# A change to a kernel

A Trainium2 kernel in raw Bass. Each change is traced through the code before it is run; then its result is given, and at the end why.

## The inputs

From the reference program:

~~~python
D_MODEL = 1024
BATCH = 1
SEQ = 512
DEPTH = 1
CHUNK = 64
N_LEFT_CHUNKS = 8
BAND = (N_LEFT_CHUNKS + 1) * CHUNK
D_MIX = D_MODEL
D_ATTN = D_MIX // 2
HEAD_DIM = 64
N_HEADS = D_ATTN // HEAD_DIM
D_POOL = D_MIX - D_ATTN
POOL_WINDOWS = (2, 4, 8, 16)
N_POOL_GROUPS = len(POOL_WINDOWS)
POOL_GROUP_DIM = D_POOL // N_POOL_GROUPS
REL_CLIP = 128
N_REL = 2 * REL_CLIP + 1
D_FF = 2816
D_IN = 3 * D_ATTN + D_POOL
EPS = 1e-6
NEG_INF = -1e30
N_DIFF_HEADS = 4
DIFF_HEAD_DIM = 64
DIFF_V_DIM = 2 * DIFF_HEAD_DIM
DIFF_WIDTH = N_DIFF_HEADS * DIFF_V_DIM
N_MLSTM_HEADS = 4
MLSTM_QK_DIM = 64
MLSTM_V_DIM = 128
MLSTM_WIDTH = N_MLSTM_HEADS * MLSTM_V_DIM
MIX_WIDTH = DIFF_WIDTH + MLSTM_WIDTH
CONV_WIDTH = 4
Q_BLOCK = 128
D_FF_2 = 4 * D_MODEL
ROPE_THETA = 10000.0
IN_WIDTH = sum(IN_SIZES)
IN_OFFSETS = tuple(int(o) for o in np.cumsum(IN_SIZES)[:-1])
CONV_CH = 2 * N_MLSTM_HEADS * MLSTM_QK_DIM
_drawn_inputs = setup_inputs
def setup_inputs(seed=0):
    out = dict(first_inputs(seed))
    for name, value in second_inputs(seed + 1).items():
        if name != "x":
            out[name + "_2"] = value
    return out
def setup_inputs(seed=0):
    import zlib
    import numpy as np
    out = dict(_drawn_inputs(seed))
    spreads = {}
    factors = {'q_norm': 4.405, 'k_norm': 4.821, 'conv_b_2': 8.0, 'b_igate_2': 8.0, 'lambda_k2_2': 6.17}
    for name, (base, spread) in spreads.items():
        noise = np.random.default_rng([zlib.crc32(name.encode()), seed]).standard_normal(out[name].shape)
        drawn = base * np.exp(spread * noise) if base else spread * noise
        out[name] = __import__('jax').numpy.asarray(drawn.astype(out[name].dtype))
    for name, factor in factors.items():
        out[name] = (out[name] * factor).astype(out[name].dtype)
    return out
~~~

## The kernel

This version passes the check below. Parts that the changes do not touch are left out, as marked.

~~~python
from contextlib import ExitStack
import numpy as np
import concourse.bass as bass
from concourse import mybir
ALU = mybir.AluOpType
ACT = mybir.ActivationFunctionType
F32 = mybir.dt.float32
F32R = mybir.dt.float32r
P = 128
S = 512
TT = S // P
D = 1024
DT = D // P
# ... lines 14 to 30 left out
C_IDENT, C_FLIP, C_SWAP, C_HSUM, C_ONES, C_MASKT, C_CAUSAL = (128 * i for i in range(7))
# ... lines 32 to 36 left out
def shape_constants():
    c = np.zeros((P, C_ALL + 2 * S), np.float32)
    p = np.arange(P)
    c[:, C_IDENT:C_IDENT + P] = np.eye(P)
    c[p, C_FLIP + P - 1 - p] = -1.0
    partner = np.where(p % 64 < 32, p + 32, p - 32)
# ... lines 43 to 48 left out
    c[:, C_MASKT:C_MASKT + P] = np.where(p[:, None] > p[None, :], -BIG, 0.0)
    c[:, C_CAUSAL:C_CAUSAL + P] = np.where(p[None, :] > p[:, None], BIG, 0.0)
# ... lines 51 to 56 left out
    c[:, C_ALL + S:] = np.sin(ang) * np.where(p % 64 < 32, -1.0, 1.0)[:, None]
# ... lines 58 to 69 left out
BLK, NBLK = numbered([
# ... lines 71 to 73 left out
    ("gate", 1), ("dqk", 8), ("dv", 4), ("mqk", 4), ("mv", 4), ("mo", 4), ("out2", 8),
    ("f3_up0", HALF), ("f3_dn0", 2 * DT), ("f3_up1", HALF), ("f3_dn1", 2 * DT)])
RES, NRES = numbered([
# ... lines 77 to 79 left out
    ("gate", 1), ("dqk", 8), ("dv", 4), ("mqk", 4), ("mv", 4), ("mo", 4), ("out2", 8),
    ("f3_up0", HALF), ("f3_dn0", DT), ("f3_up1", HALF), ("f3_dn1", DT)])
HID, NHID = numbered([("f1_up0", HALF), ("f1_up1", FT - HALF), ("f2_up0", HALF), ("f2_up1", FT - HALF),
                      ("f3_up0", HALF), ("f3_up1", HALF)])
GEN, _ = numbered([("f1", 8), ("m1", 8), ("f2", 8), ("m2", 8), ("f3", 32)])
X_NEW, _ = numbered([("input", 8), ("f2", 8), ("post", 4)])
X_ORDER = (0, 1, 6, 7, 3, 2, 4, 5)
X_TURNED, _ = numbered([("input", 8), ("m2", 8)])
TOKEN_SQ, _ = numbered([("input", 4), ("mix", 8), ("x", 4), ("out", 8)])
TOKEN_STD, _ = numbered([("mix", 4), ("out", 4)])
F3_ORDER = (0, 4, 1, 5, 2, 6, 3, 7)
SQ, _ = numbered([("m1", 8), ("f2", 8), ("m2", 16)])
SPREAD, _ = numbered([("f1", 1), ("m1", 1), ("f2", 1), ("m2", 1)])
NORM = {n: i for i, n in enumerate(["m1", "f2", "m2"])}
GAINS = ["ffn1_norm", "mix_norm", "ffn2_norm", "final_norm", "norm_mix_pre_2", "norm_mlp_pre_2"]
def build(nc, t):
    with ExitStack() as ctx:
        def sb(name, shape, dt=F32, stack=ctx):
            return stack.enter_context(nc.sbuf_tensor(name, shape, dt))
        def sem(name):
            return ctx.enter_context(nc.semaphore(name))
        with ExitStack() as s:
            x = sb("x", [P, DT, S], F32, s)
        x_low = sb("x_low", [P, DT, S], F32R)
        part = []
        over = []
        for r in range(3):
            with ExitStack() as s:
                over.append(sb(f"region{r}_f32", [P, 16, S], F32, s))
            part.append(sb(f"region{r}", [P, 16 if r < 2 else 18, S], F32R))
        w_raw, w_low = [], []
        for r in range(RING):
            with ExitStack() as s:
                w_raw.append(sb(f"w_raw{r}", [P, 1024], F32, s))
            w_low.append(sb(f"w_low{r}", [P, 1024], F32R))
        w_high = [sb(f"w_high{r}", [P, 1024], F32R) for r in range(RING)]
        const = sb("const", [P, C_ALL])
        gains = sb("gains", [P, len(GAINS), DT])
        ones_r = sb("ones_r", [P, P], F32R)
        rstd = sb("rstd", [P, S])
        sq = sb("sq", [P, 2, S])
        sq_sum = sb("sq_sum", [P, 2, S])
        std_col = sb("std_col", [P, 2 * TT])
        r_col = sb("r_col", [P, 4 * TT])
        eps_col = sb("eps_col", [P, 1])
        head_std = sb("head_std", [P, TT * 2 * HEADS])
        head_rstd = sb("head_rstd", [P, TT * 2 * HEADS])
# ... lines 127 to 133 stand in the diff
        out_std = sb("out_std", [P, TT])
        out_r = sb("out_r", [P, TT])
        qk_gain = sb("qk_gain", [P, 2])
        pool_gain = sb("pool_gain", [P, 4])
        far = sb("far", [HEADS, 1])
        conv_w = sb("conv_w", [P, CONV, 4])
        conv_b = sb("conv_b", [P, 4])
        gate_b = sb("gate_b", [P, 2])
        lam_in = sb("lam_in", [P, 4])
        lam_pr = sb("lam_pr", [P, 2])
        lam_ex = sb("lam_ex", [P, 2])
        neg_lam = sb("neg_lam", [P, 1])
        diff_gain = sb("diff_gain", [P, 1])
        mlstm_gain = sb("mlstm_gain", [P, MH])
        rel_rows = sb("rel_rows", [HEADS, N_REL])
        rel_back = sb("rel_back", [HEADS, REL_ROW])
        with ExitStack() as s:
            ff_z = sb("ff_z", [P, 2, S], F32, s)
            ff_t = sb("ff_t", [P, 2, S], F32, s)
            with ExitStack() as s2:
                ff_u = sb("ff_u", [P, 2, S], F32, s2)
                ff_s = sb("ff_s", [P, 2, S], F32, s2)
                y_tmp = sb("y_tmp", [P, 2, S], F32, s2)
            with ExitStack() as s2:
# ... lines 158 to 189 left out
                d_s = sb("d_s", [P, 2, S], F32, s2)
                d_p = sb("d_p", [P, 6, S], F32, s2)
                d_mask = sq_sum[:, 0, :]
                d_min = sb("d_min", [P, 32], F32, s2)
                d_sum = sb("d_sum", [P, 32], F32, s2)
                d_rec = sb("d_rec", [P, 32], F32, s2)
                d_lam = sb("d_lam", [P, 16], F32, s2)
                c_acc = sb("c_acc", [P, 4, S], F32, s2)
            with ExitStack() as s2:
                m_e = sb("m_e", [P, 3, S], F32, s2)
                m_dm = sb("m_dm", [P, 2, TT, P], F32, s2)
                m_num = sb("m_num", [P, MH, 2, 2 * MV], F32, s2)
                m_tok = sb("m_tok", [P, 2, TT, P], F32, s2)
                m_sqs = sq[:].rearrange("p a (b n) -> p (a b) n", n=P)
                m_full = m_e
                d_full = m_tok[:].rearrange("p a b n -> p a (b n)")
        x_tok = over[2][:, 0:8, :].rearrange("p a b -> p (a b)").rearrange("p (t d) -> p t d", t=TT)
        qk_raw = over[2][:, 8:16, :]
        by_token = lambda a: a.rearrange("p a b -> p (a b)").rearrange("p (t d) -> p t d", t=TT)
        mixed = by_token(over[2][:, 0:8, :])
        x_turn = by_token(over[2][:, 8:16, :])
        x_rows = by_token(x[:, 0:8, :])
        post_row = const[:, C_COS:C_COS + D]
        square_row = sq[:].rearrange("p a b -> p (a b)")
# ... lines 214 to 219 stand in the diff
            return over[1][:, (8 if c else 0) + t, :]
        def f3_in(k):
            return (part[1][:, k, :], part[1][:, 8 + k, :]) if k < 4 else (f3_rest[:, k - 4, :], f3_rest[:, k, :])
        def out2_bank(c, t):
            return bank[(6, 7, 1, 0)[t] if c else t]
        def f3_bank(c, t):
            return bank[(RES["f3_dn0"] + t) % BANKS if c else 4 + t]
        o_diff = over[1][:, 4:8, :]
        mqk_raw = x[:, 0:4, :]
        gate_o = x[:, 0:4, :]
        mv_raw = x[:, 4:8, :]
        plain = over[2][:, 8:13, :].rearrange("p a b -> p (a b)").rearrange("p (b n) -> p b n", n=P)
        def pool_bank(j):
            return bank[3 + j]
        def plain_unit(c, q):
            first, step = (15 - 5 * q, 6) if c else (q + 1, 5)
            return plain[:, first:first + step * q + 1:step, :]
        def plain_keys(c, k, q0=None, q1=TT):
            first = (5 * (3 - k) if c else 6 * k + 1) - k
            return plain[:, first + (k if q0 is None else q0):first + q1, :].rearrange("p b n -> p (b n)")
        mv_plain = over[2][:].rearrange("p a b -> p (a b)")[:, 0:TT * MH * MV].rearrange("p (k h c) -> p k h c", k=TT, h=MH)
        def weight_of(u):
            return over[2][:, 8 + u % WSLOTS, 0:S - u % TT * P]
        def num_bank(h, j):
            return (6, 7, 1)[(2 * h + j // 2) % 3]
        bank = [ctx.enter_context(nc.psum_tensor(f"bank{i}", [P, S], F32)) for i in range(8)]
        landed = [sem(f"landed{r}") for r in range(RING)]
        x_in = [sem(f"x_in{c}") for c in range(4)]
        ident_in, const_in = sem("ident_in"), sem("const_in")
        small_in, rel_in = sem("small_in"), sem("rel_in")
        bias_in = [sem(f"bias_in{n}") for n in range(4)]
        rel_padded, rel_stored, rel_repeated, bias_cleared = sem("rel_padded"), sem("rel_stored"), sem("rel_repeated"), sem("bias_cleared")
        consts_made, small_made = sem("consts_made"), sem("small_made")
        w_hi, w_lo, w_used = sem("w_hi"), sem("w_lo"), sem("w_used")
        acc_ready, acc_free = sem("acc_ready"), sem("acc_free")
        x_new, xt_hi, xt_lo = sem("x_new"), sem("xt_hi"), sem("xt_lo")
        sq_ready, sq_added = sem("sq_ready"), sem("sq_added")
        stat_ready, std_ready, rcol_ready, recip_ready = sem("stat_ready"), sem("std_ready"), sem("rcol_ready"), sem("recip_ready")
        bc_ready, rstd_ready = sem("bc_ready"), sem("rstd_ready")
        z_ready, s_ready, t_ready, hid_hi, hid_done = sem("z_ready"), sem("s_ready"), sem("t_ready"), sem("hid_hi"), sem("hid_done")
        ev_hi = sem("ev_hi")
        v1 = sem("dve_step")
        pool_step = sem("pool_step")
        gate_in, gain_in, lam_made, lam_summed = sem("gate_in"), sem("gain_in"), sem("lam_products_ready"), sem("lam_summed")
        pads_zero = sem("pads_zero")
# ... lines 265 to 271 stand in the diff
                                       "w_up_2", "w_down_2")}
        w_dram = {n: a.rearrange("(k p) n -> p k n", p=P) for n, a in w_dram.items()}
        CI = lambda c, n=P, rows=P: const[0:rows, c:c + n]
        def split3(pe, out, a_hi, a_lo, b_hi, b_lo, start, stop, new_block=False):
            mm = pe.matmul(out, a_hi, b_hi, start=start, stop=False)
            if new_block:
                mm.then_inc(w_used, 1)
            pe.matmul(out, a_hi, b_lo, start=False, stop=False)
            return pe.matmul(out, a_lo, b_hi, start=False, stop=stop)
        def free_bank(pe, r, it=None, step=0):
            n = r - BANKS + 1
            if it is not None:
                pe.wait_ge(acc_free, it * step + n)
            elif n > 0:
                pe.wait_ge(acc_free, n)
        def block_ready(pe, b, it=None, step=0):
            pe.wait_ge(w_lo, b + 1 if it is None else it * step + (b + 1))
        def block_parts(b, it):
            if it is None and any(0 <= b - BLK[n] < DT for n in ("f1_dn1", "f2_dn1")) and b != BLK["gate"] - RING:
                return [lambda a: a[:, (8 - (FT - HALF)) * P:]]
            if it is None and b == BLK["poolw"]:
                return [lambda a: a[:, 0:4 * P]]
            if it is None and b == BLK["gate"]:
                return [lambda a, c=c: a[:].rearrange("p (k n) -> p k n", n=P)[:, :, c:c + MH] for c in (0, 32)]
            return [lambda a: a[:]]
# ... lines 297 to 348 left out
        x_returned = [sem(f"x_returned{c}") for c in range(4)]
# ... lines 350 to 385 left out
        def _(sp):
# ... lines 387 to 425 left out
            sp_half(sp, "out2", "w_out_2", 0, 0, 4)
            sp.wait_ge(e_biased, 8 * DH)
            sp.dma_start(out_row, row("norm_mlp_post_2")).then_inc(rows_in, 16)
            sp_half(sp, "out2", "w_out_2", 1, 0, 4)
            sp_up(sp, "f3_up0", ("w_up_2",), 0, HALF)
# ... lines 431 to 435 left out
            for i in range(2 * TT):
                t_, c = i // 2, 1 - i % 2
                sp.wait_ge(y_final, i + 1)
                sp.dma_start(t["out"][0][t_ * P:(t_ + 1) * P, c * S:(c + 1) * S],
                             x_rows[:, t_, c * S:(c + 1) * S]).then_inc(out_stored, 16)
# ... lines 441 to 443 left out
        def _(act):
# ... lines 445 to 570 left out
            def ffn(f, hid):
# ... lines 572 to 574 left out
                def each(n):
                    if f == 1 and n == 0:
                        act.wait_ge(small_in, 16 * len(SMALL))
                        act.wait_ge(const_in, 16)
                        act.copy(ones_r[:], CI(C_ONES)).then_inc(ev_hi, 1)
# ... lines 580 to 582 left out
                    else:
                        act.activation(x[:, n, :], y_tmp[:, n % 2, :], ACT.Identity, scale=gains[:, 3, n:n + 1]).then_inc(x_new, 1)
                        act.wait_ge(x_new, X_NEW["f2"] + n + 1)
# ... lines 586 to 698 left out
            act.wait_ge(x_new, X_NEW["f2"] + DT)
# ... lines 700 to 829 left out
                    gate_tanh(u // 4 - 1)
                if u >= 5 and u % 2 == 1 and (u - 5) // 2 < 2 * MH:
                    m_squares(*divmod((u - 5) // 2, 2))
            act.wait_ge(m_var, 1)
            act.activation(m_dn[:], m_dn[:], ACT.Sqrt).then_inc(m_std, 1)
            for h in range(MH):
                act.wait_ge(m_norm, h + 1)
                act.activation(part[0][:, h, :], m_full[:, h % 2, :], ACT.Identity, scale=mlstm_gain[:, h:h + 1]).then_inc(m_hi, 1)
                if h == 1:
                    split_hi(BLK["out2"] + 1 + AHEAD)
            for t_ in range(TT):
                act.dma_start(x_rows[:, t_, :], x_spill[:, t_, :]).then_inc(x_returned[t_], 16)
            def mix_square(c, t_):
                act.wait_ge(acc_ready, RES["out2"] + TT * c + t_ + 1)
                if c or t_ >= 2:
                    act.wait_ge(token_sq, TOKEN_SQ["mix"] + TT * c + t_ - 1)
                act.activation(sq[:, t_ % 2, :], out2_bank(c, t_)[:], ACT.Square, scale=float(D) ** -0.5,
                               accum_out=mix_ss[:, c, t_:t_ + 1]).then_inc(token_sq, 1)
            def mix_deviation(t_):
                act.wait_ge(token_sq, TOKEN_SQ["mix"] + TT + t_ + 1)
                act.wait_ge(q_ready, 1)
                act.activation(mix_std[:, t_:t_ + 1], mix_ss[:, 1, t_:t_ + 1], ACT.Sqrt, bias=mix_ss[:, 0, t_:t_ + 1]).then_inc(token_std, 1)
            def mix_hi(t_):
                for i, n in enumerate(F3_ORDER):
                    if i == 0:
# ... lines 855 to 861 stand in the diff
                act.wait_ge(token_sq, TOKEN_SQ["x"] + t_)
                act.activation(square_row, x_rows[:, t_, :], ACT.Square, scale=float(D) ** -0.5,
                               accum_out=pre_ss[:, t_:t_ + 1]).then_inc(token_sq, 1)
            for j in range(3):
                split_hi(BLK["out2"] + 4 + j)
            for t_ in range(TT):
                mix_square(0, t_)
            split_hi(BLK["out2"] + 7)
            for t_ in range(2):
                mix_square(1, t_)
                mix_deviation(t_)
            mix_hi(0)
            split_hi(BLK["f3_up0"])
            mix_hi(1)
            mix_square(1, 2)
            mix_deviation(2)
            mix_square(1, 3)
            mix_deviation(3)
            mix_hi(2)
            split_hi(BLK["f3_up0"] + 1)
            mix_hi(3)
            def x_square_at(j):
                if j < TT:
                    x_square(j)
            def f3_splits(name, c, extra=None):
                for j in range(8):
                    split_hi(BLK[name] + 8 * c + j + AHEAD)
                    if extra is not None:
                        extra(j)
            up("f3_up0", part[0], False, lambda: None)
            for c in range(2):
                f3_splits("f3_dn0", c, x_square_at if c == 0 else None)
            up("f3_up1", part[0], False)
            def out_square(c, t_):
                act.wait_ge(o_sum, TT * c + t_ + 1)
                act.wait_ge(token_sq, TOKEN_SQ["out"] + max(TT * c + t_ - 1, 0))
                act.activation(sq[:, t_ % 2, :], f3_half(t_, c), ACT.Square, scale=float(D) ** -0.5,
                               accum_out=out_ss[:, c, t_:t_ + 1]).then_inc(token_sq, 1)
            f3_splits("f3_dn1", 0)
            for j in range(2):
                split_hi(BLK["f3_dn1"] + 8 + j + AHEAD)
            for t_ in range(TT):
                out_square(0, t_)
            for j in range(2, 6):
                split_hi(BLK["f3_dn1"] + 8 + j + AHEAD)
            act.wait_ge(q_ready, 3)
            for t_ in range(TT):
                out_square(1, t_)
# ... lines 910 to 913 left out
        def _(dve):
# ... lines 915 to 919 left out
            def split_lo(b, it=None, step=0):
                if it is None:
                    if b >= NBLK:
                        return
                    dve.wait_ge(w_hi, b + 1)
                else:
                    dve.wait_ge(w_hi, it * step + (b + 1))
                for piece in block_parts(b, it):
                    last = dve.tensor_tensor(piece(w_low[b % RING]), piece(w_raw[b % RING]), piece(w_high[b % RING]).bitcast(F32),
                                             ALU.subtract)
                last.then_inc(w_lo, 1)
# ... lines 931 to 933 left out
            def residual_lo(gen, n, g, dst):
                dve.wait_ge(xt_hi, GEN[gen] + n + 1)
                dve.scalar_tensor_tensor(dst[:, 8 + n, :], x[:, n, :], gains[:, g, n:n + 1], dst[:, n, :].bitcast(F32),
                                         ALU.mult, ALU.subtract).then_inc(xt_lo, 1)
            def norm(name):
# ... lines 939 to 942 left out
                if name == "f1":
                    split_lo(3)
                dve.wait_ge(rstd_ready, SPREAD[name] + 1)
            def up(name, dst, gated, head=None):
                per = 2 if gated else 4
                tiles = FT - HALF if (gated and name.endswith("1")) else HALF
                def turn(it):
                    for j in range(per):
# ... lines 951 to 953 left out
                        def nxt(q):
                            b = BLK[name] + q + AHEAD
                            split_lo(b) if it is None else split_lo(b, it, RING)
# ... lines 957 to 984 left out
            def down(name, blocks, each, late=None):
                for n in range(DT):
                    r = RES[name] + n
                    b = BLK[name] + n * blocks + AHEAD
                    if blocks == 2:
                        split_lo(b)
                    acc = result(r)
                    each(n, acc)
                    split_lo(b + blocks - 1)
                    if late is not None:
                        late(n)
            def add_half(n, acc):
                dve.scalar_tensor_tensor(x[:, n, :], acc[:], 0.5, x[:, n, :], ALU.mult, ALU.add).then_inc(acc_free, 1)
            def x_keep(n):
                dve.tensor_copy(x[:, n, :], x_bank(n)[:]).then_inc(x_new, 1)
            dve.memset(eps_col[:], EPS).then_inc(consts_made, 1)
            dve.memset(r_col[:], 0.0).then_inc(consts_made, 1)
            for n in range(DT):
                dve.wait_ge(xt_hi, GEN["f1"] + n + 1)
                dve.scalar_tensor_tensor(part[0][:, 8 + n, :], x_bank(n)[:], gains[:, 0, n:n + 1], part[0][:, n, :].bitcast(F32),
                                         ALU.mult, ALU.subtract).then_inc(xt_lo, 1)
                if n == 1:
                    split_lo(0)
                if n < 2:
                    x_keep(n)
            split_lo(1)
            for n in X_ORDER[2:]:
                x_keep(n)
            split_lo(2)
# ... lines 1014 to 1035 left out
            def lam_finish():
                dve.wait_ge(ev_hi, 3)
                link(dve.tensor_tensor(neg_lam[:], lam_ex[:, 1:2], lam_ex[:, 0:1], ALU.subtract))
                link(dve.tensor_scalar(neg_lam[:], neg_lam[:], -LAM_INIT, None, ALU.add))
            def ffn(f, hid):
# ... lines 1041 to 1050 left out
                def two(n, acc):
                    dve.scalar_tensor_tensor(y_tmp[:, n % 2, :], acc[:], 0.5, x[:, n, :], ALU.mult, ALU.add).then_inc(acc_free, 1)
# ... lines 1053 to 1056 left out
            split_lo(BLK["qk"] + AHEAD)
# ... lines 1058 to 1062 left out
            for i in range(8):
                acc = result(RES["qk"] + i)
                dve.tensor_tensor(qk_raw[:, i, :], acc[:], rstd[:], ALU.mult).then_inc(acc_free, 1)
                if i > 0:
                    split_lo(BLK["qk"] + i + AHEAD)
            lam_finish()
            dve.tensor_copy(head_rows[:], const[:, C_HROW:C_HROW + S]).then_inc(select_made, 1)
            split_lo(BLK["v"] + AHEAD)
            dve.wait_ge(h_std, 1)
            dve.reciprocal(head_rstd[:], head_std[:]).then_inc(h_rec, 1)
            split_lo(BLK["v"] + 1 + AHEAD)
# ... lines 1074 to 1076 left out
            for i in range(8):
                if i in (2, 4):
                    split_lo(BLK["v"] + 1 + i // 2 + AHEAD)
# ... lines 1080 to 1085 left out
            def a_min_of(u):
# ... lines 1087 to 1093 left out
                dve.tensor_tensor_reduce(out=a_s[:, u % 2, 0:n], in0=bank[4 + u % 2][:, 0:n],
                                         in1=bias[:, h % 4, S - n:S], scale=1.0, scalar=3e38, op0=ALU.add,
# ... lines 1096 to 1123 left out
            for w in range(2 * HEADS):
# ... lines 1125 to 1141 left out
                if w in (1, 4, 8, 12):
                    split_lo(BLK["u"] + (1, 4, 8, 12).index(w) + AHEAD)
# ... lines 1144 to 1159 left out
            split_lo(BLK["poolw"] + AHEAD)
            pool_out_lo(3)
            a_pair_lo(3)
            for n in range(DT):
                acc = result(RES["out1"] + n)
                dve.tensor_tensor(x[:, n, :], acc[:], x[:, n, :], ALU.add).then_inc(acc_free, 1)
                residual_lo("f2", n, 2, part[0])
                split_lo(BLK["out1"] + n + AHEAD)
            ffn(2, part[1])
            split_lo(BLK["gate"] + AHEAD)
            split_lo(BLK["dqk"] + AHEAD)
# ... lines 1171 to 1186 left out
            link(dve.tensor_scalar(scan[:, 0, :], f_raw, gate_b[0:MH, 1:2], 0.0, ALU.add, ALU.min))
            logf, f_sum, a_row, m_row = scan[:, 0, :], scan[:, 1, :], scan[:, 2, :], scan[:, 0, :]
            def gate_rows(part_):
                if part_ == 0:
# ... lines 1191 to 1193 left out
                    link(dve.tensor_tensor_scan(f_sum, logf, const[0:MH, C_SEL4:C_SEL4 + S], 0.0, ALU.add, ALU.min))
                if part_ == 1:
                    link(dve.scalar_tensor_tensor(a_row, i_raw, gate_b[0:MH, 0:1], f_sum, ALU.add, ALU.subtract))
# ... lines 1197 to 1200 left out
                if part_ == 3:
                    dve.tensor_tensor(f_sum, f_sum, m_row, ALU.add).then_inc(g_rows, 1)
# ... lines 1203 to 1207 left out
            def rope_sum(i):
# ... lines 1209 to 1211 left out
                dve.tensor_tensor(over[1][:, i, :], rope_c[:, i % 2, :], rope_s[:, i % 2, :], ALU.add).then_inc(r_full, 1)
            for i in range(8):
                if i > 0:
                    split_lo(BLK["dqk"] + i + AHEAD)
# ... lines 1216 to 1219 left out
            for i in range(6, 8):
                rope_sum(i)
                split_lo(BLK["dv"] + i - 6 + AHEAD)
            split_lo(BLK["dv"] + 2 + AHEAD)
            dve.wait_ge(g_turn, 1)
            dve.tensor_copy(gate_col[:].rearrange("p r t h -> p (r t h)"), bank[5][:, 0:2 * TT * MH]).then_inc(g_cols, 1)
            split_lo(BLK["dv"] + 3 + AHEAD)
            link(dve.memset(d_mask[:, 0:S - P], 0.0))
            link(dve.tensor_copy(d_mask[:, S - P:], CI(C_CAUSAL)))
            def d_min_of(u):
# ... lines 1230 to 1233 left out
                dve.tensor_tensor_reduce(out=d_s[:, u % 2, 0:n], in0=bank[4 + u % 2][:, 0:n],
                                         in1=d_mask[:, S - n:S], scale=1.0, scalar=3e38, op0=ALU.add,
                                         op1=ALU.min, accum_out=d_min[:, u:u + 1]).then_inc(e_biased, 1)
            def d_combine(w):
# ... lines 1238 to 1243 left out
                dve.scalar_tensor_tensor(p0, p1, d_lam[:, w % 16:w % 16 + 1], p0, ALU.mult, ALU.add).then_inc(e_prob, 1)
            def convolve(i):
                o, y = c_acc[:, i, :], mqk_raw[:, i, :]
                link(dve.tensor_scalar(o, y, conv_w[:, CONV - 1, i:i + 1], conv_b[:, i:i + 1], ALU.mult, ALU.add))
                for back in range(1, CONV):
                    ins = dve.scalar_tensor_tensor(o[:, back:], y[:, 0:S - back], conv_w[:, CONV - 1 - back, i:i + 1], o[:, back:], ALU.mult, ALU.add)
# ... lines 1250 to 1252 left out
            def m_diag_of(h):
# ... lines 1254 to 1256 left out
                dve.tensor_tensor(m_dm[:, h % 2, :, :], bank[0][:].rearrange("p (k n) -> p k n", n=P),
                                  const[:, C_MASKT:C_MASKT + P].rearrange("p (a n) -> p a n", a=1).broadcast_to([P, TT, P]),
                                  ALU.add).then_inc(m_diag, 1)
# ... lines 1260 to 1269 left out
            def conv_silu(i):
                dve.wait_ge(c_tanh, i + 1)
                dve.scalar_tensor_tensor(c_acc[:, i, :], mqk_raw[:, i, :], 1.0, c_acc[:, i, :], ALU.add, ALU.mult).then_inc(c_act, 1)
# ... lines 1273 to 1277 left out
            for w in range(4 * DH + 8):
# ... lines 1279 to 1281 left out
                if w in (0, 2, 4, 6, 8):
                    split_lo(BLK["mqk"] + w // 2 + AHEAD)
                if 1 <= w <= 4 * DH:
                    d_combine(w - 1)
                if w == 9:
                    split_lo(BLK["mv"] + 3)
# ... lines 1288 to 1298 left out
                if w == 21:
                    m_diag_of(0)
                    split_lo(BLK["mo"])
                if w == 22:
                    split_lo(BLK["mo"] + 1)
# ... lines 1304 to 1315 left out
            for u in range(MH * TT + 4):
# ... lines 1317 to 1324 left out
                if u == 1:
# ... lines 1326 to 1329 left out
                    dve.scalar_tensor_tensor(head_std[:, 0:TT * DH], bank[2][:, 0:TT * DH], 1.0 / P, head_rstd[:, 0:TT * DH],
                                             ALU.mult, ALU.add).then_inc(e_var, 1)
# ... lines 1332 to 1337 left out
                if u in (3, 6, 9, 12, 15):
                    split_lo(BLK["mo"] + 2 + u // 3 - 1)
# ... lines 1340 to 1354 left out
            dve.scalar_tensor_tensor(m_dn[:], m_dn[:], EPS, m_ss[:], ALU.mult, ALU.add).then_inc(m_var, 1)
# ... lines 1356 to 1363 left out
            def m_gated(h):
                dve.wait_ge(m_turned, h + 1)
                dve.wait_ge(mo_tanh, h + 1)
                if h >= 2:
                    dve.wait_ge(m_lo, h - 1)
                dve.scalar_tensor_tensor(m_full[:, h % 2, :], gate_o[:, h, :], 1.0, bank[4 + h % 2][:],
                                         ALU.add, ALU.mult).then_inc(m_norm, 1)
            def m_gated_lo(h):
                dve.wait_ge(m_hi, h + 1)
                dve.scalar_tensor_tensor(part[0][:, 8 + h, :], m_full[:, h % 2, :], mlstm_gain[:, h:h + 1],
                                         part[0][:, h, :].bitcast(F32), ALU.mult, ALU.subtract).then_inc(m_lo, 1)
            m_scale(0)
            m_scale(1)
            for h in range(MH):
                m_gated(h)
                if h + 2 < MH:
                    m_scale(h + 2)
                m_gated_lo(h)
                if h == 1:
                    split_lo(BLK["out2"] + 1 + AHEAD)
            for j in range(3):
                split_lo(BLK["out2"] + 4 + j)
            def mix_gained(c, t_):
                dve.wait_ge(token_sq, TOKEN_SQ["mix"] + TT * c + t_ + 1)
                dve.tensor_tensor(mixed[:, t_, c * S:(c + 1) * S], out2_bank(c, t_)[:], post_row[:, c * S:(c + 1) * S],
                                  ALU.mult).then_inc(acc_free, 1)
            def mix_scale(t_):
# ... lines 1391 to 1403 stand in the diff
            for t_ in range(TT):
                mix_gained(0, t_)
            dve.tensor_scalar(mix_ss[:, 0, :], mix_ss[:, 0, :], EPS, None, ALU.add).then_inc(q_ready, 1)
            split_lo(BLK["out2"] + 7)
            for t_ in range(2):
                mix_scale(t_)
            mix_lo(0)
            split_lo(BLK["f3_up0"])
            mix_lo(1)
            for t_ in range(2, TT):
                mix_scale(t_)
# ... lines 1415 to 1432 stand in the diff
                for t_ in range(TT):
                    acc = f3_acc("f3_dn0", c, t_)
                    dve.tensor_copy(f3_half(t_, c), acc[:]).then_inc(acc_free, 1)
            dve.wait_ge(token_sq, TOKEN_SQ["x"] + TT)
            link(dve.tensor_scalar(pre_ss[:], pre_ss[:], EPS, None, ALU.add))
            link(dve.reciprocal(pre_q[:, 0, :], pre_ss[:]))
            dve.tensor_tensor(pre_q[:, 1, :], pre_q[:, 0, :], pre_q[:, 0, :], ALU.mult).then_inc(q_ready, 1)
            up("f3_up1", part[0], False)
            def out_sum(c, t_):
                acc = f3_acc("f3_dn1", c, t_)
                dve.tensor_tensor(f3_half(t_, c), acc[:], f3_half(t_, c), ALU.add).then_inc(o_sum, 1)
            def out_gained(c, t_):
                dve.wait_ge(o_sum, TT * c + t_ + 1)
                dve.scalar_tensor_tensor(f3_out(t_, c), f3_half(t_, c), pre_q[:, 0, t_:t_ + 1], out_row[:, c * S:(c + 1) * S],
                                         ALU.mult, ALU.mult).then_inc(acc_free, 1)
            def out_final(c, t_):
                dve.scalar_tensor_tensor(x_rows[:, t_, c * S:(c + 1) * S], f3_out(t_, c), out_r[:, t_:t_ + 1],
                                         x_rows[:, t_, c * S:(c + 1) * S], ALU.mult, ALU.add).then_inc(y_final, 1)
            f3_splits("f3_dn1", 0)
            for j in range(2):
                split_lo(BLK["f3_dn1"] + 8 + j + AHEAD)
            for t_ in range(TT):
                out_sum(0, t_)
                out_gained(0, t_)
            for j in range(2, 6):
                split_lo(BLK["f3_dn1"] + 8 + j + AHEAD)
            dve.wait_ge(token_sq, TOKEN_SQ["out"] + TT)
            link(dve.tensor_tensor(out_ss[:, 0, :], out_ss[:, 0, :], pre_q[:, 1, :], ALU.mult))
            dve.tensor_scalar(out_ss[:, 0, :], out_ss[:, 0, :], EPS, None, ALU.add).then_inc(q_ready, 1)
# ... lines 1462 to 1470 left out
        def _(pool):
# ... lines 1472 to 1476 left out
            def add_square(i, which, first):
# ... lines 1478 to 1480 left out
                else:
                    pool.wait_ge(sq_added, i)
                    pool.tensor_tensor(sq_sum[:, which, :], sq_sum[:, which, :], sq[:, i % 2, :], ALU.add).then_inc(sq_added, 1)
# ... lines 1484 to 1489 left out
            for j in range(4):
# ... lines 1491 to 1494 left out
                for k in range(g + 1):
                    dst = win[:, k % 2, :]
                    link(pool.tensor_tensor(dst[:, PAD:], src[:, PAD:], src[:, PAD - 2 ** k:PAD - 2 ** k + S], ALU.add))
# ... lines 1498 to 1514 left out
        def _(pe):
# ... lines 1516 to 1526 left out
            def norm_spread(name):
# ... lines 1528 to 1532 left out
                else:
                    pe.wait_ge(x_new, X_NEW["input"] + X_ORDER.index(3) + 1)
                for i in range(TT):
                    mm = pe.matmul(bank[5][:, i * P:(i + 1) * P], r_col[:, col + i:col + i + 1].broadcast_to([P, P]), CI(C_IDENT),
# ... lines 1537 to 1561 left out
            def up(name, src, gated, gen=None, after=(), done=0):
                tiles = 2 * (FT - HALF if name.endswith("1") else HALF) if gated else HALF
                def turn(it):
                    side = done if it is None else 0
                    if it is None and gated:
                        side = 1
                        for k in range(DT):
                            side_by_side(name, side, k, src, lambda k: pe.wait_ge(xt_lo, GEN[gen] + k + 1), BLK[name] == 0)
                        after[0]()
                    for q in range(side, RING):
# ... lines 1572 to 1574 left out
                        if it is None and BLK[name] == 0 and q >= 2:
                            pe.wait_ge(x_new, X_NEW["input"] + (X_ORDER.index(6) + 1 if q == 2 else DT))
# ... lines 1577 to 1627 left out
            for n in range(DT):
                if n % 2 == 0:
                    pe.wait_ge(x_in[n // 2], 16)
                if n >= 6:
                    pe.wait_ge(x_new, X_NEW["input"] + n - 5)
                for i in range(TT):
                    mm = pe.transpose(x_bank(n)[:, i * P:(i + 1) * P], x_tok[:, i, n * P:(n + 1) * P], CI(C_IDENT))
# ... lines 1635 to 1654 left out
            def turn_rstd(dst, n, ready, done):
                pe.wait_ge(ready, 1)
                for t_ in range(TT):
                    mm = pe.transpose(dst[0:n, t_ * P:(t_ + 1) * P], head_rstd[:, n * t_:n * (t_ + 1)], CI(C_IDENT))
# ... lines 1659 to 1666 left out
            columns("qk", 8, x_in1, after_qk, need=lambda k: pe.wait_ge(xt_lo, GEN["m1"] + k + 1),
# ... lines 1668 to 1739 left out
            def a_turn(w):
                q = w % TT
                for c in range(2):
# ... lines 1743 to 1746 left out
                    for k in range(q + 1):
                        place = k if c == 0 else q - k
                        mm = pe.transpose(bank[6 + c][:, place * P:(place + 1) * P], a_p[:, u % 3, k * P:(k + 1) * P], CI(C_IDENT))
                    mm.then_inc(a_turned, 1)
            def a_spread_sums(p):
# ... lines 1752 to 1754 left out
                for q in range(TT):
                    for c in range(2):
                        at = 8 * p + TT * c + q
                        mm = pe.matmul(bank[2][64 * c:64 * (c + 1), q * P:(q + 1) * P], a_rec[:, at:at + 1].broadcast_to([P, 64]),
                                       CI(C_IDENT), start=True, stop=True)
                mm.then_inc(a_spread, 1)
            def d_turn(w):
# ... lines 1762 to 1765 left out
                for k in range(q + 1):
                    place = k if h % 2 == 0 else q - k
                    mm = pe.transpose(bank[6 + w % 2][:, place * P:(place + 1) * P], d_p[:, 2 * w % 6, k * P:(k + 1) * P], CI(C_IDENT))
# ... lines 1769 to 1813 left out
            finish(tile(BLK["gate"], RES["gate"], x_in2, need=lambda k: pe.wait_ge(xt_lo, GEN["m2"] + k + 1), m=36))
            norm_stat("m2", 2)
            def swap_halves(i):
# ... lines 1817 to 1819 left out
                pe.matmul(bank[6 + i % 2][:], CI(C_SWAP), rope_y[:, i % 4, :], start=True, stop=True).then_inc(r_perm, 1)
            def turn_x(g):
                t_, half = divmod(g, 2)
                if g == 0:
                    pe.wait_ge(x_new, X_NEW["f2"] + DT)
# ... lines 1825 to 1827 left out
                for j in range(4):
                    mm = pe.transpose(bank[4 + half][:, j * P:(j + 1) * P], x[:, 4 * half + j, t_ * P:(t_ + 1) * P], CI(C_IDENT))
# ... lines 1830 to 1836 left out
            def after_dv(j):
# ... lines 1838 to 1841 left out
                if j == 2:
                    pe.wait_ge(g_rows, 1)
                    pe.wait_ge(x_kept, 2 * TT)
                    for row, place in ((2, 0), (1, TT)):
                        for i in range(TT):
                            mm = pe.transpose(bank[5][:, (place + i) * MH:(place + i + 1) * MH], scan[:, row, i * P:(i + 1) * P],
                                              const[0:MH, C_IDENT:C_IDENT + MH])
# ... lines 1849 to 1965 left out
                    pe.wait_ge(e_lo, k + 1)
                else:
                    pe.wait_ge(m_lo, k - 3)
            def m_turn(h):
                pe.wait_ge(m_scaled, h + 1)
                if h == 0:
                    pe.wait_ge(m_prod, MH * TT)
                if h >= 2:
                    pe.wait_ge(m_norm, h - 1)
                for t_ in range(TT):
                    mm = pe.transpose(bank[4 + h % 2][:, t_ * P:(t_ + 1) * P], m_tok[:, h % 2, t_, :], CI(C_IDENT))
                mm.then_inc(m_turned, 1)
            def out2_step(c, t_, k, new):
                hi, lo = w_tiles(BLK["out2"] + 4 * c + k // 2, S)
                m_hi, m_lo_ = mix2(k)
                cols = slice(t_ * P, (t_ + 1) * P)
                mm = split3(pe, out2_bank(c, t_)[:], m_hi[:, cols], m_lo_[:, cols], hi[:, k % 2, :], lo[:, k % 2, :],
                            k == 0, k == DT - 1, new)
                if k == DT - 1:
                    finish(mm)
            def out2_first(k):
                if k % 2 == 0:
                    block_ready(pe, BLK["out2"] + k // 2)
                mix2_in(k)
# ... lines 1990 to 2006 stand in the diff
            pe.wait_ge(e_full, DH)
            pe.wait_ge(acc_free, RES["out2"])
            for k in range(4):
                out2_first(k)
                if k >= 2:
                    m_turn(k - 2)
            for k in range(4, DT):
                if k < 6:
                    m_turn(k - 2)
                out2_first(k)
            for k in range(3):
                if k % 2 == 0:
                    block_ready(pe, BLK["out2"] + 4 + k // 2)
                for t_ in range(2):
                    out2_step(1, t_, k, t_ == 0 and k == 0)
            for k in range(2):
                for t_ in range(2, TT):
                    if k == 0:
                        pe.wait_ge(acc_free, RES["out2"] + 4 - t_)
                    out2_step(1, t_, k, False)
            for t_ in range(2):
                for k in range(3, DT):
                    if t_ == 0 and k % 2 == 0:
                        block_ready(pe, BLK["out2"] + 4 + k // 2)
                    out2_step(1, t_, k, t_ == 0 and k == 3)
            for t_ in range(2, TT):
                for k in range(2, DT):
                    out2_step(1, t_, k, t_ == 3 and k in (4, 6))
                    if t_ == 2 and k == 4:
                        turn_mixed(0)
                    if t_ == 3 and k == 2:
                        turn_mixed(1)
            def up_half(q, half, x_ready):
                hi, lo = w_tiles(BLK["f3_up0"] + q)
                out = bank[(RES["f3_up0"] + q) % BANKS]
                cols = slice(2 * P * half, 2 * P * (half + 1))
                for at, k in enumerate(F3_ORDER):
                    if at in x_ready:
                        pe.wait_ge(xt_lo, x_ready[at])
                    x_hi, x_lo = f3_in(k)
                    mm = split3(pe, out[:, cols], hi[:, k, :], lo[:, k, :], x_hi[:, cols], x_lo[:, cols],
# ... lines 2048 to 2059 stand in the diff
                hi, lo = w_tiles(BLK[name] + 8 * c + k // 2, S)
                cols = slice(t_ * P, (t_ + 1) * P)
                mm = split3(pe, f3_bank(c, t_)[:], part[0][:, k, cols], part[2][:, k, cols], hi[:, k % 2, :], lo[:, k % 2, :],
                            k == 0, k == HALF - 1, new)
                if k == HALF - 1:
                    finish(mm)
            def token_down(name, c, hid, last):
                for k in range(last):
                    if c == 0 and k == 0:
                        pe.wait_ge(hid_done, HID[hid] + HALF - 2)
                    if c == 0 and k == HALF - 2:
                        pe.wait_ge(hid_done, HID[hid] + HALF)
                    if k % 2 == 0:
                        block_ready(pe, BLK[name] + 8 * c + k // 2)
                    for t_ in range(TT):
                        token_step(name, c, t_, k, t_ == 0 and k % 2 == 0)
            up("f3_up0", f3_in, False, lambda k: None, done=2)
            token_down("f3_dn0", 0, "f3_up0", HALF)
            token_down("f3_dn0", 1, "f3_up0", HALF)
            up("f3_up1", f3_in, False)
            token_down("f3_dn1", 0, "f3_up1", HALF)
            token_down("f3_dn1", 1, "f3_up1", HALF // 2)
            b = BLK["f3_dn1"] + 8
            for k in range(8, 12):
                if k % 2 == 0:
# ... lines 2085 to 2110 left out
~~~

## The check

Each version is built for the chip and then run in the instruction-level simulator with its race detector on. The run must end, and the outputs must be finite and agree with the reference within bounds. A version can fail by a data race, a semaphore race, a deadlock, NaN or inf, wrong values, a read of memory that it has not written, or a refusal by the build. The simulator fills memory that was never written with NaN and refuses most reads of bytes that still belong to an earlier tile.

## Change 1, to the kernel above

~~~diff
--- before.py
+++ after.py
@@ -127,7 +127,6 @@
         mix_ss = sb("mix_ss", [P, 2, TT])
         mix_std = sb("mix_std", [P, TT])
         mix_r = sb("mix_r", [P, TT])
-        mix_ident = sb("mix_ident", [P, 2, P])
         pre_ss = sb("pre_ss", [P, TT])
         pre_q = sb("pre_q", [P, 2, TT])
         out_ss = sb("out_ss", [P, 2, TT])
@@ -214,6 +213,8 @@
         out_row = sq_sum[:].rearrange("p a b -> p (a b)")
         def x_bank(n):
             return bank[2 + n % 6]
+        def turn_bank(t, n):
+            return bank[(2, 4, 6, 4)[t] + n // 4][:, n % 4 * P:(n % 4 + 1) * P]
         def f3_half(t, c):
             return over[1][:, (12 if c else 4) + t, :]
         def f3_out(t, c):
@@ -265,7 +266,7 @@
         rows_in = sem("gain_rows_in")
         x_turned, x_kept = sem("x_turned"), sem("x_turned_copied")
         token_sq, token_std = sem("token_squares_ready"), sem("token_std_ready")
-        p_ident, p_turned = sem("mix_scaled_identity_ready"), sem("mix_x_turned")
+        p_turned = sem("x_turned_back")
         q_ready, o_sum = sem("token_columns_ready"), sem("out_summed")
         w_dram = {n: t[n][0] for n in ("ffn1_w_gate", "ffn1_w_up", "ffn1_w_down", "w_in", "w_out",
                                        "ffn2_w_gate", "ffn2_w_up", "ffn2_w_down", "w_in_2", "w_out_2",
@@ -855,7 +856,7 @@
                         act.wait_ge(p_turned, t_ + 1)
                     if i >= 2:
                         act.wait_ge(xt_lo, GEN["f3"] + DT * t_ + i - 1)
-                    act.activation(f3_in(n)[0][:, t_ * P:(t_ + 1) * P], bank[2 * (1 + t_ % 2) + n // 4][:, n % 4 * P:(n % 4 + 1) * P],
+                    act.activation(f3_in(n)[0][:, t_ * P:(t_ + 1) * P], turn_bank(t_, n),
                                    ACT.Identity, scale=gains[:, 5, n:n + 1]).then_inc(xt_hi, 1)
             def x_square(t_):
                 act.wait_ge(x_new, X_NEW["post"] + t_ + 1)
@@ -1391,13 +1392,13 @@
                 mix_gained(1, t_)
                 dve.wait_ge(token_std, TOKEN_STD["mix"] + t_ + 1)
                 link(dve.reciprocal(mix_r[:, t_:t_ + 1], mix_std[:, t_:t_ + 1]))
-                if t_ >= 2:
-                    dve.wait_ge(p_turned, t_ - 1)
-                dve.tensor_scalar(mix_ident[:, t_ % 2, :], CI(C_IDENT), mix_r[:, t_:t_ + 1], None, ALU.mult).then_inc(p_ident, 1)
+                dve.wait_ge(x_returned[t_], 16)
+                dve.scalar_tensor_tensor(x_rows[:, t_, :], mixed[:, t_, :], mix_r[:, t_:t_ + 1], x_rows[:, t_, :],
+                                         ALU.mult, ALU.add).then_inc(x_new, 1)
             def mix_lo(t_):
                 for i, n in enumerate(F3_ORDER):
                     dve.wait_ge(xt_hi, GEN["f3"] + DT * t_ + i + 1)
-                    dve.scalar_tensor_tensor(f3_in(n)[1][:, t_ * P:(t_ + 1) * P], bank[2 * (1 + t_ % 2) + n // 4][:, n % 4 * P:(n % 4 + 1) * P],
+                    dve.scalar_tensor_tensor(f3_in(n)[1][:, t_ * P:(t_ + 1) * P], turn_bank(t_, n),
                                              gains[:, 5, n:n + 1], f3_in(n)[0][:, t_ * P:(t_ + 1) * P].bitcast(F32),
                                              ALU.mult, ALU.subtract).then_inc(xt_lo, 1)
             dve.wait_ge(rows_in, 32)
@@ -1415,18 +1416,12 @@
             mix_lo(2)
             split_lo(BLK["f3_up0"] + 1)
             mix_lo(3)
-            def x_add(t_):
-                dve.wait_ge(p_turned, t_ + 1)
-                dve.scalar_tensor_tensor(x_rows[:, t_, :], mixed[:, t_, :], mix_r[:, t_:t_ + 1], x_rows[:, t_, :],
-                                         ALU.mult, ALU.add).then_inc(x_new, 1)
             def f3_splits(name, c):
                 for j in range(8):
                     split_lo(BLK[name] + 8 * c + j + AHEAD)
             def f3_acc(name, c, t_):
                 dve.wait_ge(acc_ready, RES[name] + TT * c + t_ + 1)
                 return f3_bank(c, t_)
-            for t_ in range(TT):
-                x_add(t_)
             up("f3_up0", part[0], False, lambda: None)
             for c in range(2):
                 f3_splits("f3_dn0", c)
@@ -1990,17 +1985,15 @@
                 for t_ in range(TT):
                     out2_step(0, t_, k, t_ == 0 and k % 2 == 0)
             def turn_mixed(t_):
-                pe.wait_ge(x_returned[t_], 16)
+                pe.wait_ge(x_new, X_NEW["post"] + t_ + 1)
                 if t_ == 0:
                     pe.wait_ge(acc_free, RES["out2"] + TT)
-                if t_ >= 2:
-                    pe.wait_ge(xt_lo, GEN["f3"] + DT * (t_ - 1))
-                where = lambda n: bank[2 * (1 + t_ % 2) + n // 4][:, n % 4 * P:(n % 4 + 1) * P]
+                if t_ == 2:
+                    pe.wait_ge(acc_free, RES["out2"] + TT + 2)
+                if t_ == 3:
+                    pe.wait_ge(xt_lo, GEN["f3"] + DT * 2)
                 for n in range(DT):
-                    pe.matmul(where(n), x_rows[:, t_, n * P:(n + 1) * P], CI(C_IDENT), start=n % 4 == 0, stop=False)
-                pe.wait_ge(p_ident, t_ + 1)
-                for n in range(DT):
-                    mm = pe.matmul(where(n), mixed[:, t_, n * P:(n + 1) * P], mix_ident[:, t_ % 2, :], start=False, stop=n % 4 == 3)
+                    mm = pe.transpose(turn_bank(t_, n), x_rows[:, t_, n * P:(n + 1) * P], CI(C_IDENT))
                 mm.then_inc(p_turned, 1)
             pe.wait_ge(m_ncp, 2 * MH)
             pe.wait_ge(m_exp, TT * MH)
@@ -2048,12 +2041,12 @@
                                 half == 0 and at == 0, half == 1 and at == DT - 1, half == 0 and at == 0 and q == 0 or half == 1 and at == 0 and q == 1)
                 return mm
             turned_by = lambda t_, at: GEN["f3"] + DT * t_ + at + 1
-            turn_mixed(2)
             block_ready(pe, BLK["f3_up0"])
             up_half(0, 0, {0: turned_by(1, DT - 1)})
+            turn_mixed(2)
             turn_mixed(3)
             block_ready(pe, BLK["f3_up0"] + 1)
-            up_half(1, 0, {0: turned_by(2, DT - 1)})
+            up_half(1, 0, {})
             finish(up_half(0, 1, {at: turned_by(3, at) for at in range(DT)}))
             finish(up_half(1, 1, {}))
             def token_step(name, c, t_, k, new):
~~~

### Trace

1. Hunks in order.
- `mix_ident` ([P,2,P] F32, 1 KiB per partition) goes.
- `turn_bank(t, n)` arrives: t=0 banks 2,3; t=1 banks 4,5; t=2 banks 6,7; t=3 banks 4,5.
- `p_ident` goes; `p_turned` gets a new name string.
- ACT `mix_hi` reads `turn_bank`.
- DVE `mix_scale` drops its identity scaling and the `p_turned` wait. It waits on `x_returned[t_]` and writes `x_rows` with `x_new` +1.
- DVE `mix_lo` reads `turn_bank`.
- `x_add` and its loop go.
- PE `turn_mixed` waits on `x_new`, plus `acc_free` for t=0 and t=2 and `xt_lo` for t=3, then issues eight transposes instead of sixteen matmuls.
- PE tail: `turn_mixed(2)` moves from before to after `up_half(0, 0, ...)`, and `up_half(1, 0, ...)` loses its wait.

2. Space and names: SBUF only shrinks. Every printed use of `mix_ident` and `p_ident` is in a removed line. `x_returned` is built at line 348 or later, but it is used inside engine bodies after that.

3. Is the new DVE instruction legal and ordered? `scalar_tensor_tensor(x_rows, mixed, mix_r column, x_rows)` has both inputs in SBUF, all starting at partition 0. `mix_r` comes from the `link`ed reciprocal, the kernel's own step idiom. The right half of `mixed[:, t_]` is written by `mix_gained(1, t_)`, with that `link`ed reciprocal in between. The reload of `x_rows` is covered by `dve.wait_ge(x_returned[t_], 16)`. It closes if `link` waits for the instruction it is given; its body is left out.

4. Does `x_new` count correctly? POST has four increments, formerly from `x_add(0..3)`, now from `mix_scale(0..3)`, in the same order. `x_square(t_)` still waits POST+t+1. The PE waits POST+t+1 before reading row block t, so it sees the finished sum.

5. Deadlock question for `turn_mixed(0)`, issued on PE after `out2_step(1, 2, 4)`. It needs `mix_scale(0)`, which needs `acc_ready` of (1,0), `token_sq` and `token_std`. Both (1,0) and (1,1) finish in the earlier `for t_ in range(2)` loop. ACT runs `mix_square(1,0)` and `mix_deviation(0)`, needing only `q_ready` 1 from DVE before `mix_scale`. `turn_mixed(1)` needs `mix_scale(1)`, likewise available. ACT's `mix_hi(0)` needs `p_turned` 1. No cycle here.

6. Banks for turns 0 and 1. Banks 2,3 held out2 (0,2),(0,3), and the wait `acc_free >= RES["out2"]+TT` covers `mix_gained(0,3)`, which itself waits for ACT's square. Banks 4,5 were last read by `m_gated`. The `m_lo` values feeding out2 come later on DVE, though `mix2_in`'s body is partly left out. The bank choice for turn 1 is unchanged.

7. Banks for turn 2: 6,7 held out2 (1,0),(1,1), and `acc_free >= RES["out2"]+TT+2` covers both DVE reads. `mix_gained` follows `token_sq`, covering ACT. Turn 3 on banks 4,5 waits `xt_lo >= GEN["f3"]+16`, which is all of `mix_lo(1)`, and each lo step follows its hi step. Good, provided `up_half` does not use 6,7.

8. Which banks does `up_half` write? `bank[(RES["f3_up0"] + q) % BANKS]`. `BANKS` and the head of the RES list are left out, so they must be bounded by what the passing version needs.
- Before `up_half(0,0)` the old PE stream had passed `turn_mixed(2)`, hence `p_ident >= 3`: `mix_scale(2)` was complete and with it `mix_gained(1,2)`, the reader of bank 1. `mix_gained(1,3)`, reader of bank 0, was not covered, so q=0 on bank 0 would race in the old version.
- Banks 2,3 held turn 2 unread, so q=0 there would clobber it.
- Banks 4,5 were about to be overwritten by the old `turn_mixed(3)` between the two halves of q=0.
- That leaves bank 1, or 6 or 7.
- The old wait `{0: turned_by(2, DT - 1)}` on `up_half(1,0)` guards columns 0..255, which are only t=0,1, so its purpose is bank reuse: q=1 on bank 2, just vacated by turn 2. This points to q=0 on bank 1. The printed tail of RES agrees: `gate` contributes 1 and the other printed entries are multiples of 4, while `f3_bank` keeps c=0 on banks 4..7 and c=1 on `% BANKS`, as with BANKS = 4.

9. Who reads bank 1 now, and when? `out2_bank(1, 2)` is bank 1. DVE order: `mix_scale(0)`, `mix_scale(1)`, `mix_lo(0)`, split, `mix_lo(1)`, then `mix_scale(2)` with `mix_gained(1, 2)` reading bank 1. ACT order: `mix_hi(1)`, then `mix_square(1, 2)` reading bank 1.
PE order after the change: finish out2 (1,3), `block_ready(BLK["f3_up0"])`, `up_half(0, 0, {0: turned_by(1, 7)})`. The waits are:
- `w_lo` for the block, signalled before `mix_lo(1)`;
- `xt_lo >= GEN["f3"]+16`, signalled by the last op of `mix_lo(1)`;
- earlier, `x_new >= POST+2` from `turn_mixed(1)`.

None covers `mix_gained(1,2)`, whose `acc_free` would be RES["out2"]+TT+3, nor `mix_square(1,2)`. `free_bank` is not called in `up_half`. The `x_new >= POST+3` wait now comes after, in the moved `turn_mixed(2)`.

10. Consequence in real order: the sixteenth `xt_lo` releases PE to write bank 1 with start=True in columns 0..255, just as DVE goes on to `mix_scale(2)` and reads bank 1. ACT's square may also be reading. The PSUM page says two engines on one bank and quadrant at once raise a collision, and the partial sum of out2 (1,2) can be overwritten before `mixed` takes it.

11. Other case: if q=0 were on bank 6 or 7, the new `turn_mixed(2)` would write banks 6,7 between the two halves of the open group, destroying it. This alternative is faulty too.

12. `up_half(1,0)` with `{}`: q=1 on bank 2 needs turn 0 drained, and turn 3's `xt_lo` wait gives that. Its source columns for t=0,1 are ready. `up_half(0,1)` still waits for turn 3's parts, which cover turn 2 through DVE order.

13. Weighing: the arithmetic, counts and turn banks 2 to 7 hold. The moved `turn_mixed(2)` took away the only wait separating the first up-projection writes from the readers of out2 (1,2). It is met on essentially every schedule, since the release comes directly before the read. The forecast is a data race on a PSUM bank; wrong values would be its consequence.

Verdict before the run: it fails with a data race (chance of passing: 6 in 100).

### Result

The version failed with a data race.

~~~text
PsumBankConflict: PSUM bank conflict (core 0): PE WRITE(bank1) and the earlier Activation READ(bank1) both use PSUM bank 1, partitions 0-31, and nothing orders them: the earlier instruction is Activation instruction #679 and engine PE is only synchronized with Activation instructions through #678.
Prior Instruction I-2108 : ACT Activation wait:S[token_squares_ready]>=9 out=[dt.float32@sq_set:[[1024, 128], [1, 512]], dt.float32@mix_ss_set+6:[[8, 128], [1, 1]]] in=[dt.float32@bank1_set:[[512, 128], [1, 512]], 0, 0.03125, 0] func=ActivationFunctionType.Square  update:S[token_squares_ready]++1
Current Instruction I-8539 :  PE Matmult wait:S[xt_lo]>=48 out=[dt.float32@bank1_set:[[512, 128], [1, 256]]] in=[dt.float32r@region1_set:[[8192, 128], [1, 256]], dt.float32r@w_high2_set:[[1024, 128], [1, 128]]] start_tensor_calc=True stop_tensor_calc=False tile_size=(128, 128) tile_position=(0, 0)  update:S[w_used]++1
~~~

## Trying a fix

Step 9 found this: PE's Matmult at `xt_lo` >= 48 is `up_half(0, 0)`, writing bank 1 against ACT's `mix_square(1, 2)`. A repair needs the third column-half `acc_free`, whose `mix_gained(1, 2)` already follows that square; waiting there keeps the moved `turn_mixed(2)`.

~~~diff
--- before.py
+++ after.py
@@ -2043,4 +2043,5 @@
             turned_by = lambda t_, at: GEN["f3"] + DT * t_ + at + 1
             block_ready(pe, BLK["f3_up0"])
+            pe.wait_ge(acc_free, RES["out2"] + TT + 3)
             up_half(0, 0, {0: turned_by(1, DT - 1)})
             turn_mixed(2)
~~~

The count RES["out2"] + TT + 3 is reached by `mix_gained(1, 2)`, after the ACT square and its own read of bank 1. Neither needs `up_half(0, 0)`, so no cycle arises; bank 2 for `up_half(1, 0)` is covered by turn 3's `xt_lo` wait. The remaining risk is a hidden second fault, such as the read of `mixed` two DVE steps after its write, or a left-out bank use. Passing is likely. Chance of passing: 86 in 100.

The patched version passed the check.

The run confirms that the added wait orders the bank 1 readers before the write and that no second fault shows; the patched version was not run on a chip. The patch cures the fault. It gives up any start of `up_half(0, 0)` before `mix_gained(1, 2)` is done, and keeps the moved `turn_mixed(2)`. This count is not the only one that serves: a wait on `x_new` for `X_NEW["post"] + 3` at the same place would cover both readers too, since `mix_scale(2)` raises it after `mix_gained(1, 2)`. For the same reason the `acc_free` wait inside `turn_mixed(2)`, for `RES["out2"] + TT + 2`, was already redundant behind that block's `x_new` wait, and it is harmless.

## Why change 1 failed

The deciding rule comes from the message and the PSUM page of the Trainium skill: two engines on one bank and quadrant must be ordered. Before the change, `turn_mixed(2)` stood ahead of the write, and its `p_ident` wait for 3 covered both readers. A chip can be harmed: overlap raises `PSUM_COLLISION` and spoils reads, and an early `start=True` write can replace the sum before it is read.

The trace in hindsight. The forecast was right, and step 9 decided it. Step 8 rested on left-out lines, since `BANKS` and the head of RES are not printed; its inference of bank 1 is confirmed by the message, which makes the alternative in step 11 moot. The message names the Activation reader; the DVE reader that step 10 puts first is unprotected by the same code, but this run did not report it. Step 10 misses the order between the two: `mix_gained(1, 2)` waits on `token_sq` for `mix_square(1, 2)`, so Activation's read is the first one at risk and the two never read at once; the DVE read therefore need not follow the release directly, as step 13 has it. The sum of out2 (1,2) that step 10 calls partial is finished by then, because its last matmul stands ahead of `up_half(0, 0)` on PE.

To carry over. When a block that holds waits is moved behind an instruction that writes a PSUM bank, list those waits and check that each earlier access to the same bank and quadrant by another engine is still ordered before the first write.
